# A change to a kernel

A Trainium2 kernel in Tile. Each change is traced through the code before it is run; then its result is given, and at the end why.

## The inputs

From the reference program:

~~~python
D_MODEL = 1024
BATCH = 1
SEQ = 512
DEPTH = 1
MIX_WIDTH = D_MODEL
NSA_WIDTH = MIX_WIDTH // 2
NSA_HEAD_DIM = 64
NSA_HEADS = NSA_WIDTH // NSA_HEAD_DIM
NSA_KV_HEADS = 2
NSA_GROUP = NSA_HEADS // NSA_KV_HEADS
NSA_KV_WIDTH = NSA_KV_HEADS * NSA_HEAD_DIM
CMP_STRIDE = 16
CMP_BLOCK = 2 * CMP_STRIDE
CMP_HIDDEN = 4 * NSA_HEAD_DIM
SEL_BLOCK = 64
N_SELECT = 16
WINDOW = 512
Q_BLOCK = 128
FORCED_SCORE = 1.0e4
MLSTM_WIDTH = MIX_WIDTH - NSA_WIDTH
MLSTM_HEADS = 4
MLSTM_V_DIM = MLSTM_WIDTH // MLSTM_HEADS
MLSTM_QK_DIM = MLSTM_V_DIM // 2
MLSTM_QK_WIDTH = MLSTM_HEADS * MLSTM_QK_DIM
MLSTM_CHUNK = 64
CONV_WIDTH = 4
REL_BUCKETS = 32
REL_MAX_DISTANCE = 128
MEM_TOKENS = 256
XATTN_HEADS = 4
XATTN_HEAD_DIM = D_MODEL // XATTN_HEADS
D_FF = -(-8 * D_MODEL // (3 * 256)) * 256
NORM_EPS = 1e-6
NEG_INF = -1.0e30
IN_WIDTH = sum(IN_SIZES)
IN_OFFSETS = tuple(int(o) for o in np.cumsum(IN_SIZES)[:-1])
DEPTH_2 = 2
N_A = DEPTH_2 // 2
N_B = DEPTH_2 - N_A
N_HEADS = 16
def setup_inputs(seed=0):
    out = dict(first_inputs(seed))
    for name, value in second_inputs(seed + 1).items():
        if name != "x":
            out[name + "_2"] = value
    return out
def setup_inputs(seed=0):
    import zlib
    import numpy as np
    out = dict(_drawn_inputs(seed))
    spreads = {}
    factors = {'cmp_pos_k': 8.0,
     'cmp_pos_v': 6.615,
     'conv_b': 5.522,
     'mlstm_norm': 3.57,
     'mix_norm_post': 3.404,
     'xattn_norm_pre': 4.263,
     'mem_norm': 2.747,
     'xattn_norm_post': 4.194,
     'ffn_norm_pre': 3.757,
     'ffn_norm_post': 5.925,
     'ffn1_norm_2': 8.0,
     'mix_norm_2': 8.0,
     'ffn2_norm_2': 8.0,
     'conv_b_pw1_2': 59.51,
     'conv_b_dw_2': 53.205,
     'conv_ln_g_2': 45.592,
     'conv_ln_b_2': 64.0,
     'conv_b_pw2_2': 61.584,
     'kv_norm_2': 26.468,
     'final_norm_2': 8.698}
    for name, (base, spread) in spreads.items():
        noise = np.random.default_rng([zlib.crc32(name.encode()), seed]).standard_normal(out[name].shape)
        drawn = base * np.exp(spread * noise) if base else spread * noise
        out[name] = __import__('jax').numpy.asarray(drawn.astype(out[name].dtype))
    for name, factor in factors.items():
        out[name] = (out[name] * factor).astype(out[name].dtype)
    return out
~~~

## The kernel

This version passes the check below. Parts that the changes do not touch are left out, as marked.

~~~python
import math
from contextlib import ExitStack
import numpy as np
import concourse.bass as bass
import concourse.tile as tile
from concourse import mybir
from concourse._compat import with_exitstack
F32 = mybir.dt.float32
F32R = mybir.dt.float32r
AF = mybir.ActivationFunctionType
ALU = mybir.AluOpType
P = 128
S = 512
D = 1024
KT = D // P
NT = S // P
DFF = 2816
FT = DFF // P
FH = FT // 2
MEM = 256
NEG = -1.0e30
FLOOR = 1.0e29
NSA_H = 8
BUCKETS = 32
CMP_N = 31
BW = 640
WB = (3, 4)
XORDER = "Q0 Q1 Q2 P3 Q3 P4 S0 P5 S1 V0 Q4 Q5 P6 S2 V1 Q6 P7 Q7 S3 V2 V3"
WHOLE = slice(0, S)
HALVES = (slice(0, S // 2), slice(S // 2, S))
VECS = [
    ("mix_norm_pre", 8), ("mix_norm_post", 8), ("xattn_norm_pre", 8), ("mem_norm", 8),
    ("xattn_norm_post", 8), ("ffn_norm_pre", 8), ("ffn_norm_post", 8),
    ("ffn1_norm_0", 8), ("ffn1_norm_1", 8), ("mix_norm_0", 8), ("mix_norm_1", 8),
# ... lines 35 to 43 left out
VW = _o
@with_exitstack
def kernel_body(ctx: ExitStack, tc: tile.TileContext, t: dict, out: bass.AP, stop=None):
    nc = tc.nc
    const = ctx.enter_context(tc.tile_pool(name="const", bufs=1))
    act_p = ctx.enter_context(tc.tile_pool(name="act_p", bufs=1))
    wp = ctx.enter_context(tc.tile_pool(name="wp", bufs=3))
    dramp = ctx.enter_context(tc.tile_pool(name="dramp", bufs=1, space=bass.MemoryType.DRAM))
    uid = [0]
    def nm(s):
        uid[0] += 1
        return f"{s}_{uid[0]}"
    psum = ctx.enter_context(tc.tile_pool(name="psum", bufs=1, space=bass.MemoryType.PSUM))
    banks = {"mm": 2, "sc": 3, "tr": 2, "po": 1}
    turn = {"mm": ["mm"], "at": ["sc"]}
    def ps_tile(tag):
        return psum.tile([P, 512], F32, tag=tag, bufs=banks[tag], name=nm(tag))
    def next_tile(kind):
        turn[kind].append(turn[kind].pop(0))
        return ps_tile(turn[kind][-1])
    def mm_tile():
        return next_tile("mm")
    def at_tile():
        return next_tile("at")
    def f32(ap):
        return ap.bitcast(F32)
    vec = const.tile([P, VW], F32, name="vec")
    nc.scalar.dma_start(vec, t["vecs"])
    def load_x():
        xa = act_p.tile([P, KT, S], F32, name=nm("x"), tag="x")
        return xa, [xa[:, j] for j in range(KT)]
    xa, x = load_x()
    w_first = None
    for j in range(KT):
        nc.sync.dma_start(x[j], t["xT"][j * P : (j + 1) * P, :])
        if j == 0:
            w_first = wp.tile([P, D], F32, tag="wraw", bufs=WB[0], name="w_first")
            nc.sync.dma_start(w_first, t["w_in_f"][0])
    ident = const.tile([P, P], F32, name="ident")
    nc.scalar.dma_start(ident, t["ident"])
    tri = const.tile([P, P], F32, name="tri")
    nc.scalar.dma_start(tri, t["tri"])
    t_strict = const.tile([P, P], F32, name="t_strict")
    nc.scalar.dma_start(t_strict, t["tri_strict"])
    ones = const.tile([P, P], F32, name="ones")
    nc.vector.memset(ones, 1.0)
    nhalf = const.tile([P, 4], F32, name="nhalf")
    nc.gpsimd.memset(nhalf, -0.5)
    def v(name, j):
        o = VOFF[name] + j
        return vec[:, o : o + 1]
    def split(src, hi, lo, scale=None):
        if scale is None:
            nc.scalar.activation(hi, src, AF.Copy)
            nc.vector.tensor_tensor(lo, src, f32(hi), ALU.subtract)
        else:
            nc.scalar.activation(hi, src, AF.Copy, scale=scale)
            nc.vector.scalar_tensor_tensor(lo, src, scale, f32(hi), ALU.mult, ALU.subtract)
    def load_w(ap, width, raw=None):
        if raw is None:
            raw = wp.tile([P, width], F32, tag="wraw", bufs=WB[0], name=nm("wraw"))
            nc.sync.dma_start(raw, ap)
        hi = wp.tile([P, width], F32R, tag="whi", bufs=WB[1], name=nm("whi"))
        lo = wp.tile([P, width], F32R, tag="wlo", bufs=WB[1], name=nm("wlo"))
        split(raw, hi, lo)
        return hi, lo
    def mm3(ps, lh, ll, rh, rl, start, stop):
        nc.tensor.matmul(ps, lh, rh, start=start, stop=False)
        nc.tensor.matmul(ps, lh, rl, start=False, stop=False)
        nc.tensor.matmul(ps, ll, rh, start=False, stop=stop)
    def proj(ps, w, xs, ts=WHOLE):
        hi, lo = w
        for k in range(KT):
            sl = slice(k * P, (k + 1) * P)
            mm3(ps[:, ts], hi[:, sl], lo[:, sl], xs[k][0][:, ts], xs[k][1][:, ts], k == 0, k == KT - 1)
    def square_acc(src, j, state, ts=WHOLE, apart=False, eng=nc.gpsimd):
        if j == KT - 1 and apart:
            if "last" not in state:
                state["last"] = act_p.tile([P, S], F32, tag="sqlast", name=nm("sqlast"))
            nc.scalar.activation(state["last"][:, ts], src[:, ts], AF.Square)
            return
        sq = act_p.tile([P, S], F32, tag="sq", bufs=2, name=nm("sq"))
        nc.scalar.activation(sq[:, ts], src[:, ts], AF.Square)
        if j == 0:
            state["first"] = sq
        elif j == 1:
            state["acc"] = act_p.tile([P, S], F32, tag="sqacc", name=nm("sqacc"))
            eng.tensor_tensor(state["acc"][:, ts], state["first"][:, ts], sq[:, ts], ALU.add)
        else:
            eng.tensor_tensor(state["acc"][:, ts], state["acc"][:, ts], sq[:, ts], ALU.add)
    def inv_rms(state, eps=1e-6, ts=WHOLE, psum_only=False):
        if not state:
            for j in range(KT):
                square_acc(x[j], j, state, eng=nc.vector)
        w = ts.stop - ts.start
        n = w // P
        pr = at_tile()
        accs = [state[k] for k in ("acc", "last") if k in state]
        for a, acc in enumerate(accs):
            for i in range(n):
                c = ts.start + i * P
                nc.tensor.matmul(pr[:, 4 * a + i : 4 * a + i + 1], acc[:, c : c + P], ones[:, 0:1], start=True, stop=True)
        ms = act_p.tile([P, 4], F32, tag="ms", bufs=2, name=nm("ms"))
        nc.vector.tensor_scalar(ms[:, :n], pr[:, :n], 1.0 / D, eps, ALU.mult, ALU.add)
        if len(accs) == 2:
            nc.vector.scalar_tensor_tensor(ms[:, :n], pr[:, 4 : 4 + n], 1.0 / D, ms[:, :n], ALU.mult, ALU.add)
        rt = act_p.tile([P, 4], F32, tag="rt", bufs=3, name=nm("rt"))
        nc.gpsimd.tensor_tensor(rt[:, :n], ms[:, :n], nhalf[:, :n], ALU.pow)
        pb = at_tile()
        for i in range(n):
            nc.tensor.transpose(pb[:, i * P : (i + 1) * P], rt[:, i : i + 1].to_broadcast([P, P]), ident)
        if psum_only:
            return rt, pb[:, :w]
        rb = act_p.tile([P, w], F32, tag="rb", bufs=2, name=nm("rb"))
        nc.vector.tensor_copy(rb, pb[:, :w])
        return rt, rb
    def split_x(j, gname):
        h = act_p.tile([P, S], F32R, tag=f"xh{j}", name=nm(f"xh{j}"))
        lo = act_p.tile([P, S], F32R, tag=f"xl{j}", name=nm(f"xl{j}"))
        split(x[j], h, lo, v(gname, j))
        return h, lo
    def post_norm_add(y, state, nxt):
        st2, xs = {}, []
        for j in range(KT):
            xs.append([act_p.tile([P, S], F32R, tag=f"x{q}{j}", name=nm(f"x{q}{j}")) for q in "hl"])
        def step(ts):
            _, rb = inv_rms(state, ts=ts, psum_only=True)
            for j in range(KT):
                nc.vector.tensor_tensor(y[j][:, ts], y[j][:, ts], rb, ALU.mult)
                nc.gpsimd.tensor_tensor(x[j][:, ts], x[j][:, ts], y[j][:, ts], ALU.add)
                split(x[j][:, ts], xs[j][0][:, ts], xs[j][1][:, ts], v(nxt, j))
        return xs, st2, step
    def ffn(fp, xs, st, wg, wu, wd, out_cb, head=0, tail=0, step=None):
        r = []
        def up(p, pg, pu):
            if not r:
                r.append(inv_rms(st)[1])
            rb = r[0]
            gr = fp.tile([P, S], F32, tag="gr", bufs=2, name=nm("gr"))
            nc.vector.tensor_tensor(gr, pg, rb, ALU.mult)
            nc.scalar.activation(gr, gr, AF.Silu)
            su = fp.tile([P, S], F32, tag="su", bufs=2, name=nm("su"))
            nc.vector.tensor_tensor(su, pu, rb, ALU.mult)
            nc.vector.tensor_tensor(su, su, gr, ALU.mult)
            hh = fp.tile([P, S], F32R, tag=f"hh{p}", name=nm("hh"))
            hl = fp.tile([P, S], F32R, tag=f"hl{p}", name=nm("hl"))
            split(su, hh, hl)
            return hh, hl
        def down(half, n, ws, pd, h, ts=WHOLE):
            for k in range(FH):
                hi, lo = ws[k // 6]
                sl = slice(k % 6 * P, (k % 6 + 1) * P)
                mm3(pd[:, ts], hi[:, sl], lo[:, sl], h[k][0][:, ts], h[k][1][:, ts], k == 0, k == FH - 1)
        for half in range(2):
            h = []
            nh = 0 if half else head
            ws = [(load_w(wg[n], D), load_w(wu[n], D)) for n in range(nh)]
            pss = [(mm_tile(), at_tile()) for n in range(nh)]
            for ts in HALVES:
                for n in range(nh):
                    for q in range(2):
                        proj(pss[n][q], ws[n][q], xs, ts)
            for p in range(FH):
                n = half * FH + p
                if p < nh:
                    pg, pu = pss[p]
                else:
                    g = load_w(wg[n], D)
                    u = load_w(wu[n], D)
                    pg = mm_tile()
                    proj(pg, g, xs)
                    pu = at_tile()
                    proj(pu, u, xs)
                h.append(up(p, pg, pu))
            def load_down(n):
                return [load_w(wd[half, n][:, a * P : b * P], (b - a) * P) for a, b in ((0, 6), (6, FH))]
            nt = tail if half else 0
            for n in range(KT - nt):
                pd = mm_tile() if n % 2 else at_tile()
                down(half, n, load_down(n), pd, h)
                out_cb(half, n, pd, WHOLE)
            ws = {n: load_down(n) for n in range(KT - nt, KT)}
            pds = {n: mm_tile() if n % 2 else at_tile() for n in ws}
            for ts in HALVES:
                for n in ws:
                    down(half, n, ws[n], pds[n], h, ts)
                    out_cb(half, n, pds[n], ts)
                if nt and step:
                    step(ts)
    def linear_out(xs, w, cb, tail=0, step=None):
        for n in range(KT - tail):
            wt = load_w(w[n], D)
            ps = mm_tile() if n % 2 else at_tile()
            proj(ps, wt, xs)
            cb(n, ps, WHOLE)
        ws = {n: load_w(w[n], D) for n in range(KT - tail, KT)}
        pss = {n: mm_tile() if n % 2 else at_tile() for n in ws}
        for ts in HALVES:
            for n in ws:
                proj(pss[n], ws[n], xs, ts)
                cb(n, pss[n], ts)
            if step:
                step(ts)
    def dump():
        for j in range(KT):
            nc.sync.dma_start(out[j * P : (j + 1) * P, :], x[j])
    def open_pool(name, side, **kw):
        st_ = ExitStack()
        return st_, st_.enter_context(tc.tile_pool(name=name, bufs=1, side=side, **kw))
    raw0 = []
    xs, st = [], {}
    for j in range(KT):
        xs.append(split_x(j, "mix_norm_pre"))
        if j == 0:
            raw0.append(load_w(None, D, w_first))
    for j in range(KT):
        square_acc(x[j], j, st, apart=True)
    rt, rb = inv_rms(st)
    yn_s, yn = open_pool("yn", "left")
    ml_s, mp = open_pool("ml", "left")
    na_s, na = open_pool("na", "right")
    cmp_s, cq = open_pool("cq", "right")
    def feat(i):
        w = raw0.pop() if raw0 else load_w(t["w_in_f"][i], D)
        ps = mm_tile()
        proj(ps, w, xs)
        return ps
    cmpx = {}
    for i, nme in enumerate(("kc", "vc")):
        ps = feat(i)
        X = cq.tile([P, 2, 544], F32, name=f"X{nme}")
        nc.gpsimd.memset(X[:, :, 496:544], 0.0)
        nc.vector.tensor_tensor(X[0:64, 0, 0:512], ps[0:64], rb[0:64], ALU.mult)
        nc.vector.tensor_tensor(X[64:128, 1, 0:511], ps[64:128, 1:512], rb[64:128, 1:512], ALU.mult)
# ... lines 278 to 281 left out
    gsum = mp.tile([P, S], F32, name="gsum")
    nc.vector.tensor_tensor(gsum, ps, rb, ALU.mult)
    gsig = cq.tile([32, S], F32, name="gsig")
    nc.scalar.activation(gsig, gsum[0:32], AF.Sigmoid)
    bq = cq
    relb = bq.tile([BUCKETS + 1, NSA_H], F32, name="relb")
    nc.vector.memset(relb[BUCKETS : BUCKETS + 1, :], NEG)
    nc.scalar.dma_start(relb[0:BUCKETS, :], t["rel_bias_T"])
    onehot = bq.tile([P, 1024], F32, tag="Xh", name="onehot")[0 : BUCKETS + 1, 0:BW]
    nc.scalar.dma_start(onehot, t["onehot"])
    flip = bq.tile([P, 2, 64], F32, tag="hidT", name="flip").rearrange("p a b -> p (a b)")
    nc.scalar.dma_start(flip, t["flip"])
    urow = bq.tile([P, 1024], F32, tag="Xl", name="urow")[0:NSA_H, 0:BW]
    for c in range(2):
        pb = at_tile()
        sl = slice(c * 320, (c + 1) * 320)
        nc.tensor.matmul(pb[:NSA_H, :320], relb, onehot[:, sl], start=True, stop=True)
        nc.vector.tensor_copy(urow[:, sl], pb[:NSA_H, :320])
    uscr = dramp.tile([NSA_H, BW], F32, name="uscr")
    nc.scalar.dma_start(uscr, urow)
    _, T = load_x()
    for h in range(NSA_H):
        b = uscr[h : h + 1, 0:1]
        tf = mp.tile([P, 516], F32, tag=f"smo{h % 4}", name=nm("tf"))[:, :S]
        nc.scalar.dma_start(tf, bass.AP(tensor=b.tensor, offset=b.offset, ap=[[1, P], [1, S]]))
        pf = at_tile()
        nc.tensor.matmul(pf, flip, tf, start=True, stop=True)
        nc.scalar.activation(T[h], pf, AF.Copy, scale=-1.0)
    kz = {}
    for bi, br in enumerate(("slc", "win")):
        ps = feat(3 + bi)
        for kv in range(2):
            z = na.tile([P, S], F32, name=f"kz_{br}{kv}")
            r0, r1 = kv * 64, kv * 64 + 64
            o0, o1 = 64 - kv * 64, 128 - kv * 64
            nc.gpsimd.memset(z[o0:o1], 0.0)
            nc.vector.tensor_tensor(z[r0:r1], ps[r0:r1], rb[r0:r1], ALU.mult)
            kz[br, kv] = z
    qn = []
    for p in range(4):
        ps = feat(5 + p)
        q = na.tile([P, S], F32, name=f"qn{p}")
        nc.vector.scalar_tensor_tensor(q, ps, -0.125, rb, ALU.mult, ALU.mult)
        qn.append(q)
    gtok = na.tile([P, NT, 24], F32, name="gtok")
# ... lines 327 to 330 left out
    kcz = na.tile([P, P], F32, name="kcz")
    nc.gpsimd.memset(kcz, 0.0)
    vbd = na.tile([P, P], F32, name="vbd")
    nc.gpsimd.memset(vbd, 0.0)
    w2 = cq.tile([P, 2, 2, P], F32, name="w2")
    nc.scalar.dma_start(w2, t["cmp_w2"])
    for which, nme in enumerate(("kc", "vc")):
        X = cmpx[nme]
        Xp = cq.tile([P, 16, 2, 32], F32, tag="Xp", name=nm("Xp"))
        po = VOFF["pos_k" if which == 0 else "pos_v"]
        for kv in range(2):
            xa = X[:, kv, 0:1]
# ... lines 343 to 345 left out
        Xh = cq.tile([P, 16, 64], F32R, tag="Xh", name=nm("Xh"))
        Xl = cq.tile([P, 16, 64], F32R, tag="Xl", name=nm("Xl"))
        split(Xp.rearrange("p a b c -> p a (b c)"), Xh, Xl)
        ph = at_tile()
        for c in range(4):
# ... lines 351 to 355 left out
        hid = cq.tile([64, 256], F32, tag="hid", name=nm("hid"))
# ... lines 357 to 360 left out
        hidT = cq.tile([P, 2, 64], F32, tag="hidT", name=nm("hidT"))
        nc.vector.tensor_copy(hidT, pt[:, 0:128].rearrange("p (i c) -> p i c", i=2))
        pc = at_tile()
        if which == 0:
# ... lines 365 to 367 left out
            nc.vector.tensor_copy(kcz[64:128, 32:64], pc[64:128, 32:64])
        else:
            for i in range(2):
                nc.tensor.matmul(pc[0:64, :P], hidT[:, i], w2[:, 1, i], start=i == 0, stop=i == 1)
            nc.vector.tensor_copy(vbd[0:32, 0:64], pc[0:32, 0:64])
            nc.vector.tensor_copy(vbd[32:64, 64:128], pc[32:64, 64:128])
    def token_tiles(chunks, wd, xs_, ntok, cb, ws=None):
        per = 1024 // wd
        ws = ws or [load_w(c, 1024) for c in chunks]
        for i in range(ntok):
            ps = mm_tile()
            ts_ = slice(i * P, (i + 1) * P)
            for k in range(KT):
                hi, lo = ws[k // per]
                sl = slice((k % per) * wd, (k % per + 1) * wd)
                mm3(ps[:, :wd], xs_[k][0][:, ts_], xs_[k][1][:, ts_], hi[:, sl], lo[:, sl], k == 0, k == KT - 1)
            cb(i, ps[:, :wd])
    vnsa = na.tile([P, NT, 256], F32, name="vnsa")
    token_tiles([t["w_in_v"][c] for c in range(2)], 256, xs, NT,
                lambda i, ps: nc.scalar.activation(vnsa[:, i], ps, AF.Copy, scale=rt[:, i : i + 1]))
    cmp_s.close()
    nw_s, nw = open_pool("nw", "right")
    ymix = []
    Pc = [nw.tile([P, P], F32, name=f"Pc{i}") for i in range(NT)]
    for i in range(NT):
        nc.gpsimd.memset(Pc[i], 0.0)
    def coef(sums, h, br, floor):
        sc = nw.tile([P, NT], F32, tag="coef", bufs=4, name=nm("coef"))
        if floor:
            nc.vector.tensor_scalar(sums, sums, 1e-30, None, ALU.max)
        nc.vector.reciprocal(sc, sums)
        nc.vector.tensor_tensor(sc, sc, gtok[:, :, 3 * h + br], ALU.mult)
        return sc
    def softmax_rows(ps, bias, ptile, sm, masked):
        nmx = nw.tile([P, 1], F32, tag="nmx", bufs=8, name=nm("nmx"))
        nc.vector.tensor_tensor_reduce(masked, ps, bias, 1.0, FLOOR, ALU.add, ALU.min, nmx)
        nc.scalar.activation(ptile, masked, AF.Exp, bias=nmx, scale=-1.0, accum_out=sm)
    def nsa_cmp(p):
        heads = (p, 4 + p)
        cs_ = [nw.tile([P, NT], F32, tag=f"cs{hx}", bufs=2, name=nm("cs")) for hx in range(2)]
        for i in range(NT):
            n_i = 8 * i + 7
            sc = ps_tile("sc")
            nc.tensor.matmul(sc[:, 0:P], qn[p][:, i * P : (i + 1) * P], kcz, start=True, stop=True)
            for hx, h in enumerate(heads):
                c0 = 415 - 128 * i
                msk = nw.tile([P, 32], F32, tag="cmsk", bufs=4, name=nm("cmsk"))
                softmax_rows(sc[:, 32 * hx : 32 * hx + n_i], T[h][:, c0 : c0 + 16 * (n_i - 1) + 1 : 16],
                             Pc[i][:, 32 * hx : 32 * hx + n_i], cs_[hx][:, i : i + 1], msk[:, :n_i])
        for hx, h in enumerate(heads):
            cf = coef(cs_[hx], h, 0, True)
            for i in range(NT):
                seg = Pc[i][:, 32 * hx : 32 * hx + 32]
                nc.gpsimd.tensor_scalar(seg, seg, cf[:, i : i + 1], 1.0, ALU.mult, ALU.mult)
    def nsa_cmp_out(p):
        po = ps_tile("po")
        ptc = ps_tile("tr")
        for i in range(NT):
            nc.tensor.transpose(ptc[:, i * P : (i + 1) * P], Pc[i], ident)
        PcT = nw.tile([P, S], F32, tag="PcT", name=nm("PcT"))
        nc.vector.tensor_copy(PcT, ptc)
        nc.tensor.matmul(po, vbd, PcT, start=True, stop=False)
        return po
    def nsa_scores(p, bi, hx):
        br, h = ("slc", "win")[bi], p + 4 * hx
        sums = nw.tile([P, NT], F32, tag="sums", bufs=4, name=nm("sums"))
        Ps = []
        for i in range(NT):
            L = (i + 1) * P
            sc = ps_tile("sc")
            nc.tensor.matmul(sc[:, :L], qn[p][:, i * P : (i + 1) * P], kz[br, hx][:, :L], start=True, stop=True)
            pt_ = nw.tile([P, L], F32, tag=f"P{i}", bufs=3, name=nm("P"))
            softmax_rows(sc[:, :L], T[h][:, S - L :], pt_, sums[:, i : i + 1], pt_)
            Ps.append(pt_)
        cf = coef(sums, h, 1 + bi, False)
        for i in range(NT):
            nc.gpsimd.tensor_scalar(Ps[i], Ps[i], cf[:, i : i + 1], 1.0, ALU.mult, ALU.mult)
        return Ps
    def nsa_transpose(hx, Ps):
        pt = nw.tile([P, 1280], F32, tag=f"PT{hx}", name=nm("PT"))
        o = 0
        for js in ((0,), (1,), (2, 3)):
            tr = ps_tile("tr")
# ... lines 451 to 455 left out
            if js[0] == 0:
                nc.vector.tensor_copy(pt[:, o : o + c], tr[:, :c])
            else:
                nc.scalar.activation(pt[:, o : o + c], tr[:, :c], AF.Copy)
            o += c
        return pt
    def nsa_values(po, bi, PT):
        o = 0
        for j in range(NT):
            n = S - j * P
            for hx in range(2):
                c0 = bi * 128 + hx * 64
                nc.tensor.matmul(po[64 * hx : 64 * hx + 64, j * P :], vnsa[:, j, c0 : c0 + 64],
                                 PT[hx][:, o : o + n], start=False, stop=bi == 1 and j == NT - 1)
            o += n
    units = [(p, bi, hx) for p in range(4) for bi in range(2) for hx in range(2)]
    live, PT, po = {}, {}, None
    nsa_cmp(0)
    for u in range(len(units) + 1):
        if u < len(units):
            live[u] = nsa_scores(*units[u])
        if u:
# ... lines 478 to 481 left out
            if hx == 1:
                nsa_values(po, bi, PT)
                if bi == 1:
                    yh = yn.tile([P, S], F32R, name=f"ynh{p}")
                    yl = yn.tile([P, S], F32R, name=f"ynl{p}")
# ... lines 487 to 491 left out
    for c in range(4):
        ps = feat(9 + c)
        u = mp.tile([P, 516], F32, tag="smo3", name=nm("cu"))[:, : 3 + S]
        nc.gpsimd.memset(u[:, 0:3], 0.0)
        nc.vector.tensor_tensor(u[:, 3:], ps, rb, ALU.mult)
        a = mp.tile([P, 516], F32, tag=f"smo{c % 2}", name=nm("ca"))[:, :S]
# ... lines 498 to 501 left out
        if c < 2:
            zs = []
            for hf in range(2):
                z = mp.tile([P, S], F32, name=f"qm{c}{hf}")
# ... lines 506 to 510 left out
        else:
            z = mp.tile([P, S], F32, name=f"km{c}")
            nc.scalar.activation(z, a, AF.Silu, bias=v("conv_b", c))
            qkm.append(z)
    vml = mp.tile([P, NT, 4, 130], F32, name="vml")
# ... lines 516 to 522 left out
    for h in range(4):
        ps = feat(13 + h)
        z = mp.tile([P, 516], F32, tag=f"smo{h}", name=nm("smo"))[:, :S]
# ... lines 526 to 530 left out
    kmem = [kvm.tile([P, MEM], F32, name=f"kmem{n}") for n in range(KT)]
    vmem = [kvm.tile([P, D], F32, name=f"vmem{i}") for i in range(2)]
    mm_s, mq = open_pool("mq", "right")
    mst, ms_ = {}, []
    for j in range(KT):
        mt = mq.tile([P, MEM], F32, tag="memT", bufs=3, name=nm("memT"))
        nc.scalar.dma_start(mt, t["memT"][j * P : (j + 1) * P, :])
        if j % 2 == 0:
            h2 = act_p.tile([P, 2, MEM], F32R, tag=f"xh{j // 2}", name=nm("memh"))
            l2 = act_p.tile([P, 2, MEM], F32R, tag=f"xl{j // 2}", name=nm("meml"))
# ... lines 541 to 546 left out
    ig = lp.tile([4, S], F32, name="ig")
    fg = lp.tile([4, S], F32, name="fg")
# ... lines 549 to 551 left out
    ab = lp.tile([4, S], F32, name="ab")
# ... lines 553 to 556 left out
    Fc = lp.tile([4, S], F32, name="Fc")
    nc.vector.tensor_tensor_scan(Fc, ones[0:4, 0:1].to_broadcast([4, S]), fg, 0.0, ALU.mult, ALU.add)
    nc.vector.tensor_tensor(ig, ig, Fc, ALU.subtract)
    nM = lp.tile([P, S], F32, name="nM")
# ... lines 561 to 564 left out
    pg = ps_tile("tr")
# ... lines 566 to 568 left out
    Gt = lp.tile([P, NT, 4], F32, name="Gt")
    emt = lp.tile([P, NT, 4], F32, name="emt")
# ... lines 571 to 573 left out
    selh = lp.tile([P, 4, P], F32, name="selh")
    nc.gpsimd.memset(selh, 0.0)
    nc.scalar.dma_start(selh[0:4], t["selh"])
    for hp in range(2):
        As = {}
        for h in (2 * hp, 2 * hp + 1):
            pb = ps_tile("tr")
            nc.tensor.matmul(pb, selh[:, h], nM, start=True, stop=True)
            Mb = lp.tile([P, NT, P], F32, tag="Mb", name=nm("Mb"))
            pbv = pb.rearrange("p (i c) -> p i c", i=4)
            nc.vector.tensor_tensor(Mb, pbv, tri.unsqueeze(1).to_broadcast([P, NT, P]), ALU.add)
            for j in range(NT):
                n = S - j * P
                sc = ps_tile("sc")
                nc.tensor.matmul(sc[:, :n], qkm[2 + hp][:, j * P : (j + 1) * P], qkm[hp][h % 2][:, j * P :],
                                 start=True, stop=True)
                W = lp.tile([P, n], F32, tag=f"Wm{h % 2}{j}", name=nm("Wm"))
                nc.scalar.activation(W[:, 0:P], Mb[:, j], AF.Exp, bias=Gt[:, j, h : h + 1])
                if n > P:
                    nc.scalar.activation(W[:, P:], pb[:, (j + 1) * P :], AF.Exp, bias=Gt[:, j, h : h + 1])
                nc.vector.scalar_tensor_tensor(W, sc[:, :n], 0.125, W, ALU.mult, ALU.mult)
                As[h, j] = W
        yt = lp.tile([P, NT, 2, P], F32, tag="yt", name=nm("yt"))
        for i in range(NT):
            pn = ps_tile("sc").rearrange("p (h d) -> p h d", h=2)
# ... lines 599 to 603 left out
            dn = lp.tile([P, 2], F32, tag="dn", bufs=4, name=nm("dn"))
            sq_ = lp.tile([P, 2], F32, tag="sqs", bufs=4, name=nm("sqs"))
            nsq = lp.tile([P, P], F32, tag="nsq", bufs=2, name=nm("nsq"))
# ... lines 607 to 611 left out
            nc.vector.scalar_tensor_tensor(dn, sq_, 1.0 / 128, dn, ALU.mult, ALU.add)
            nc.gpsimd.tensor_tensor(dn, dn, nhalf[:, 0:2], ALU.pow)
            for hx in range(2):
                nc.vector.tensor_scalar(yt[:, i, hx], pn[:, hx, 0:P], dn[:, hx : hx + 1], None, ALU.mult)
        for hx in range(2):
            h = 2 * hp + hx
            nc.scalar.activation(smo[h], smo[h], AF.Sigmoid)
            tr = ps_tile("tr")
# ... lines 620 to 622 left out
            yh = act_p.tile([P, S], F32R, tag=f"xh{4 + h}", name=nm("yh"))
            yl = act_p.tile([P, S], F32R, tag=f"xl{4 + h}", name=nm("yl"))
            split(smo[h], yh, yl, v("mlstm_norm", h))
            ymix.append((yh, yl))
    lp_s.close()
    ml_s.close()
    def mem_keys(n):
        w = load_w(t["w_xk"][n], D)
        ps = mm_tile()
        proj(ps, w, ms_, slice(0, MEM))
        nc.vector.tensor_tensor(kmem[n], ps[:, :MEM], mrb, ALU.mult)
    def mem_values(g, ws=None):
        token_tiles([t["w_xv"][g, c] for c in range(2)], 256, ms_, 2,
                    lambda i, ps: nc.scalar.activation(vmem[i][:, g * 256 : (g + 1) * 256], ps, AF.Copy,
                                                       scale=mrt[:, i : i + 1]), ws)
    for n in range(KT):
        mem_keys(n)
    for g in range(2):
        mem_values(g)
    xa, x = load_x()
    for j in range(KT):
        nc.sync.dma_start(x[j], t["xT"][j * P : (j + 1) * P, :])
    yp_s, yp = open_pool("yp", "left")
    y = [yp.tile([P, S], F32, name=f"y{j}") for j in range(KT)]
    yst = {}
    def y_cb(gname):
        def cb(n, ps, ts):
            square_acc(ps, n, yst, ts, True)
            nc.scalar.activation(y[n][:, ts], ps[:, ts], AF.Copy, scale=v(gname, n))
        return cb
    xs, st, norm = None, None, None
    def mix_step(ts):
        nonlocal xs, st, norm
        if norm is None:
            for g in (2, 3):
                mem_values(g)
            xs, st, norm = post_norm_add(y, yst, "xattn_norm_pre")
        norm(ts)
    linear_out(ymix, t["w_out"], y_cb("mix_norm_post"), 2, mix_step)
    yp_s.close()
    yn_s.close()
    mm_s.close()
    turn.update(mm=["mm", "tr"], at=["sc", "sc", "sc", "po"])
    if stop == "mix":
        dump()
        kv_s.close()
        return
    xp_s, xp = open_pool("xp", "left")
    qp_s, qp = open_pool("qp", "right")
    oh = []
    def x_proj(n):
        if n < head:
            ps = pss[n]
        else:
            wt = load_w(t["w_xq"][n], D)
            ps = mm_tile() if n % 2 else at_tile()
            proj(ps, wt, xs)
        return ps
    def x_query(n, ps):
        d = n % 2
        qf = qp.tile([P, S], F32, tag="qf", bufs=2, name=nm("qf"))
        nc.vector.scalar_tensor_tensor(qf, ps, 1.0 / 16.0, rb, ALU.mult, ALU.mult)
        h = qp.tile([P, S], F32R, tag=f"qxh{d}", bufs=2, name=nm("qxh"))
        lo = qp.tile([P, S], F32R, tag=f"qxl{d}", bufs=2, name=nm("qxl"))
        split(qf, h, lo)
        qx[n] = (h, lo)
    def x_scores(hd):
        km2, prs = [], []
        for d in range(2):
            h = qp.tile([P, MEM], F32R, tag=f"kh{d}", bufs=2, name=nm("kh"))
            lo = qp.tile([P, MEM], F32R, tag=f"kl{d}", bufs=2, name=nm("kl"))
            split(kmem[2 * hd + d], h, lo)
            km2.append((h, lo))
        for i in range(NT):
# ... lines 697 to 701 left out
            st_ = qp.tile([P, 4], F32, tag="xst", bufs=8, name=nm("xst"))
            nc.vector.tensor_reduce(st_[:, 0:1], sc[:, :MEM], mybir.AxisListType.X, ALU.max, negate=True)
            pr = qp.tile([P, MEM], F32, tag="xpr", bufs=8, name=nm("xpr"))
            nc.scalar.activation(pr, sc[:, :MEM], AF.Exp, bias=st_[:, 0:1], accum_out=st_[:, 1:2])
            nc.vector.reciprocal(st_[:, 2:3], st_[:, 1:2])
            nc.gpsimd.tensor_scalar(pr, pr, st_[:, 2:3], 1.0, ALU.mult, ALU.mult)
            prs.append(pr)
        return prs
    def x_values(hd, prs):
        vs_ = []
        for m in range(2):
            h = qp.tile([P, 256], F32R, tag=f"vh{m}", name=nm("vh"))
            lo = qp.tile([P, 256], F32R, tag=f"vl{m}", name=nm("vl"))
            split(vmem[m][:, hd * 256 : hd * 256 + 256], h, lo)
            vs_.append((h, lo))
        pT = []
        for m in range(2):
# ... lines 719 to 721 left out
            h = qp.tile([P, S], F32R, tag=f"pTh{m}", name=nm("pTh"))
            lo = qp.tile([P, S], F32R, tag=f"pTl{m}", name=nm("pTl"))
            split(tr, h, lo)
            pT.append((h, lo))
        for d in range(2):
# ... lines 727 to 731 left out
            h = xp.tile([P, S], F32R, name=f"oh{f}")
            lo = xp.tile([P, S], F32R, name=f"ol{f}")
            split(ps, h, lo)
            oh.append((h, lo))
    qx = {}
    head = 3
    ws = [load_w(t["w_xq"][n], D) for n in range(head)]
    pss = [mm_tile() if n % 2 else at_tile() for n in range(head)]
    for ts in HALVES:
        for n in range(head):
            proj(pss[n], ws[n], xs, ts)
    _, rb = inv_rms(st)
    prs = {}
    for step in XORDER.split():
        k, n = step[0], int(step[1:])
        if k == "P":
# ... lines 748 to 750 left out
        elif k == "S":
            prs[n] = x_scores(n)
        else:
            x_values(n, prs[n])
    qp_s.close()
    yp_s, yp = open_pool("yp2", "right")
    y = [yp.tile([P, S], F32, name=f"yx{j}") for j in range(KT)]
    yst = {}
    xs, st, step = post_norm_add(y, yst, "ffn_norm_pre")
    linear_out(oh, t["w_xo"], y_cb("xattn_norm_post"), 3, step)
    xp_s.close()
    yp_s.close()
    kv_s.close()
    if stop == "xattn":
        dump()
        return
    fs = ExitStack()
    fp = fs.enter_context(tc.tile_pool(name="fp", bufs=1))
    y = [fp.tile([P, S], F32, name=f"yf{j}") for j in range(KT)]
    yst = {}
    def ff_cb(half, n, ps, ts):
        if half == 0:
            nc.scalar.activation(y[n], ps, AF.Copy)
        else:
            nc.vector.tensor_tensor(y[n][:, ts], y[n][:, ts], ps[:, ts], ALU.add)
            square_acc(y[n], n, yst, ts, True)
            nc.scalar.activation(y[n][:, ts], y[n][:, ts], AF.Copy, scale=v("ffn_norm_post", n))
    xs2, st2, step = post_norm_add(y, yst, "ffn1_norm_0")
    ffn(fp, xs, st, t["wg0"], t["wu0"], t["wd0"], ff_cb, 2, 2, step)
    xs, st = xs2, st2
    fs.close()
    if stop == "ffn":
        dump()
        return
    last_add = [None]
    def half_ffn(xs, st, idx, nxt, head=0, tail=0, step=None, ap=False):
        st2, xs2 = {}, []
        def cb(half, n, ps, ts):
            last_add[0] = nc.vector.scalar_tensor_tensor(x[n][:, ts], ps[:, ts], 0.5, x[n][:, ts], ALU.mult, ALU.add)
            if half == 1:
                if nxt is not None:
                    xs2.append(split_x(n, nxt))
                square_acc(x[n], n, st2, ts, ap)
        with tc.tile_pool(name=f"fp{idx}", bufs=1) as fp:
            ffn(fp, xs, st, t[f"wg{idx}"], t[f"wu{idx}"], t[f"wd{idx}"], cb, head, tail,
                step and (lambda ts: step(st2, ts)))
        return xs2, st2
    xs, st = half_ffn(xs, st, 1, "mix_norm_0", head=2)
    if stop == "f1":
        dump()
        return
    rt, rb = inv_rms(st)
    cs = ExitStack()
    cp = cs.enter_context(tc.tile_pool(name="cp", bufs=1))
    conv = []
    macc = cp.tile([P, S], F32, name="macc")
    lst = {}
    dmask = cp.tile([P, 32], F32, name="dmask")
    nc.scalar.dma_start(dmask, t["dmask"])
    wtap = cp.tile([P, KT * 32], F32, name="wtap")
    nc.scalar.dma_start(wtap, t["w_tap"])
    def glu(j):
# ... lines 813 to 818 left out
        gt = cp.tile([P, S], F32, tag="gt", bufs=2, name=nm("gt"))
        nc.vector.tensor_tensor(gt, pg, rb, ALU.mult)
        nc.scalar.activation(gt, gt, AF.Sigmoid, bias=v("b_pw1", KT + j))
        gl = cp.tile([P, 544], F32, tag="gl", bufs=3, name=nm("gl"))
        nc.gpsimd.memset(gl[:, 0:30], 0.0)
        nc.gpsimd.memset(gl[:, 542:544], 0.0)
        nc.vector.tensor_tensor(gl[:, 30:542], pa, rb, ALU.mult)
        nc.vector.scalar_tensor_tensor(gl[:, 30:542], gl[:, 30:542], v("b_pw1", j), gt, ALU.add, ALU.mult)
        if j == KT - 1:
            return (gl,)
        R = cp.tile([P, 4, 540], F32, tag="R", bufs=2, name=nm("R"))
        scr = dramp.tile([P, 544], F32, tag="glscr", bufs=2, name=nm("glscr"))
# ... lines 831 to 836 left out
    def depthwise(j, gl, R):
        G = 5
        wbd = cp.tile([P, 32, 32], F32, tag="wbd", bufs=2, name=nm("wbd"))
# ... lines 840 to 846 left out
        c = cp.tile([P, S], F32, name=f"conv{j}")
        c2 = cp.tile([P, S], F32, tag="c2", bufs=2, name=nm("c2"))
# ... lines 849 to 862 left out
    def last_diagonals(j):
        wdh = cp.tile([P, 31], F32R, name="wdh")
        wdl = cp.tile([P, 31], F32R, name="wdl")
# ... lines 866 to 868 left out
        for k in range(n_pe):
            pair = []
            for q, w in enumerate((wdh, wdl)):
                d_ = cp.tile([P, P], F32R, name=f"dg{q}_{k}")
# ... lines 873 to 876 left out
    def depthwise_last(j, gl, dg):
        glh = cp.tile([P, 542], F32R, name="glh")
        gll = cp.tile([P, 542], F32R, name="gll")
# ... lines 880 to 883 left out
        c = cp.tile([P, S], F32, name=f"conv{j}")
        c2 = cp.tile([P, S], F32, tag="c2", bufs=2, name=nm("c2"))
# ... lines 886 to 891 left out
        pac = cp.tile([P, S], F32, name="pac")
        for k in range(n_pe, n_pe + n_pool):
            pt = cp.tile([P, S], F32, tag="ptap", bufs=3, name=nm("ptap"))
# ... lines 895 to 913 left out
    lm = cp.tile([P, 8], F32, name="lm")
# ... lines 915 to 921 left out
    m2 = cp.tile([P, 4], F32, name="m2")
# ... lines 923 to 925 left out
    pb = at_tile()
# ... lines 927 to 931 left out
    mu = cp.tile([P, S], F32, name="mu")
# ... lines 933 to 936 left out
    for j in range(KT):
# ... lines 938 to 941 left out
        h = act_p.tile([P, S], F32R, tag=f"xh{j}", name=nm("ch"))
        lo = act_p.tile([P, S], F32R, tag=f"xl{j}", name=nm("cl"))
# ... lines 944 to 946 left out
    def pw2_cb(n, ps, ts):
        nc.vector.scalar_tensor_tensor(x[n], ps, v("b_pw2", n), x[n], ALU.add, ALU.add)
        xs2.append(split_x(n, "ffn2_norm_0"))
        square_acc(x[n], n, st2)
# ... lines 951 to 955 left out
    xs, st = half_ffn(xs2, st2, 2, "kv_norm")
# ... lines 957 to 960 left out
    kp = kvs.enter_context(tc.tile_pool(name="kp", bufs=1))
    rt, rb = inv_rms(st)
    ksh = []
    for n in range(KT):
# ... lines 965 to 967 left out
        k_ = kp.tile([P, S], F32, tag=f"ksh{n}", name=f"ksh{n}")
        nc.vector.tensor_tensor(k_, ps, rb, ALU.mult)
        ksh.append(k_)
    vsh = kp.tile([P, NT, D], F32, name="vsh")
# ... lines 972 to 975 left out
    xs = [split_x(j, "ffn1_norm_1") for j in range(KT)]
    xs, st = half_ffn(xs, st, 3, "mix_norm_1")
# ... lines 978 to 981 left out
    rt, rb = inv_rms(st)
    ss = ExitStack()
    sp = ss.enter_context(tc.tile_pool(name="sp", bufs=1))
    at_out = []
    def stick_proj(ps, w, half):
        hi, lo = w
        for k in range(4 * half, 4 * half + 4):
            sl = slice(k * P, (k + 1) * P)
            mm3(ps, hi[:, sl], lo[:, sl], xs[k][0], xs[k][1], k == 0, k == KT - 1)
    def stick_scores(n, hx, ps):
        qz = sp.tile([P, S], F32, tag=f"qz{hx}", bufs=2, name=nm("qz"))
# ... lines 993 to 996 left out
        for i in range(NT):
            L = (i + 1) * P
            sc = mm_tile()
            nc.tensor.matmul(sc[:, :L], qz[:, i * P : (i + 1) * P], ksh[n][:, :L], start=True, stop=True)
            be = sp.tile([P, L], F32, tag=f"be{i}", bufs=2, name=nm("be"))
            ob = sp.tile([P, S + 1], F32, tag="ob", bufs=3, name=nm("ob"))
            rm = sp.tile([P, S], F32, tag="rm", bufs=3, name=nm("rm"))
            dg = sp.tile([P, P], F32, tag="dg", bufs=3, name=nm("dg"))
# ... lines 1005 to 1010 left out
            nc.scalar.activation(be[:, L - P : L], dg, AF.Sigmoid, scale=0.125)
            nc.gpsimd.memset(ob[:, L : L + 1], 1.0)
            nc.vector.tensor_tensor_scan(rm[:, :L][:, ::-1], ob[:, 1 : L + 1][:, ::-1], ob[:, 1 : L + 1][:, ::-1],
                                         1.0, ALU.mult, ALU.bypass)
            nc.gpsimd.tensor_tensor(be, be, rm[:, :L], ALU.mult)
            Ws.append(be)
        return Ws
    def stick_transpose(hx, Ws):
        pt = sp.tile([P, 1280], F32, tag=f"PT{hx}", bufs=1, name=nm("PT"))
        o = 0
        for js in ((0,), (1,), (2, 3)):
# ... lines 1022 to 1027 left out
            if js[0] == 0:
                nc.scalar.activation(pt[:, o : o + c], tr[:, :c], AF.Copy)
            else:
                nc.vector.tensor_copy(pt[:, o : o + c], tr[:, :c])
            o += c
        return pt
    def stick_values(n, PTs):
        po = at_tile()
# ... lines 1036 to 1043 left out
        h = kp.tile([P, S], F32R, tag=f"ksh{n}", name=f"sh{n}")
        lo = sp.tile([P, S], F32R, name=f"sl{n}")
        split(po, h, lo)
        at_out.append((h, lo))
    w = load_w(t["w_q"][0], D)
# ... lines 1049 to 1052 left out
    for u in range(2 * KT + 1):
        n, hx = u // 2, u % 2
        Wn = stick_scores(n, hx, qps if hx == 0 else q_now) if u < 2 * KT else None
        if hx == 0:
            q_now = qps
# ... lines 1058 to 1069 left out
    def wo_cb(n, ps, ts):
        nc.vector.tensor_tensor(x[n], x[n], ps, ALU.add)
        xs2.append(split_x(n, "ffn2_norm_1"))
        square_acc(x[n], n, st2)
    linear_out(at_out, t["w_o"], wo_cb)
    ss.close()
    kvs.close()
    if stop == "stick":
        dump()
        return
    rows = []
    def final(st, ts):
        rows.append(inv_rms(st, ts=ts, psum_only=True)[1])
        if len(rows) < len(HALVES):
            return
        with tc.issue_after(last_add[0].ins):
            for ts, rb in zip(HALVES, rows):
                rs = act_p.tile([P, S], F32, tag="rb", bufs=2, name=nm("rs"))
                nc.scalar.activation(rs[:, ts], rb, AF.Copy)
                for j in range(KT):
                    nc.scalar.activation(x[j][:, ts], x[j][:, ts], AF.Copy, scale=v("final_norm", j))
                    if j in (3, 7):
                        nc.gpsimd.tensor_tensor(x[j][:, ts], x[j][:, ts], rs[:, ts], ALU.mult)
                    else:
                        nc.vector.tensor_tensor(x[j][:, ts], x[j][:, ts], rb, ALU.mult)
                    if j in (3, 7):
                        nc.sync.dma_start(out.rearrange("(j p) s -> p j s", p=P)[:, j - 3 : j + 1, ts],
                                          xa[:, j - 3 : j + 1, ts])
    half_ffn(xs2, st2, 4, None, tail=2, step=final, ap=True)
def _tile_cols(w):
    K, N = w.shape
    return np.ascontiguousarray(w.reshape(K // P, P, N // P, P).transpose(2, 1, 0, 3)).reshape(N // P, P, K)
def _tile_rows(w, per):
    K, N = w.shape
    return np.ascontiguousarray(w.reshape(K // (P * per), per, P, N).transpose(0, 2, 1, 3)).reshape(-1, P, per * N)
def _quarters(w):
    return np.stack([_tile_rows(w[:, g : g + 256], 4) for g in range(0, w.shape[1], 256)])
def _tile_down(w):
    a = w.reshape(2, FH, P, KT, P).transpose(0, 3, 2, 1, 4)
    return np.ascontiguousarray(a).reshape(2, KT, P, FH * P)
def _bucket(d):
    n = np.maximum(d, 0)
    nf = np.maximum(n, 1).astype(np.float32)
    big = 16 + (np.log(nf / np.float32(16)) / np.float32(math.log(8.0)) * np.float32(16)).astype(np.int32)
    return np.where(n < 16, n, np.minimum(big, BUCKETS - 1))
def _layout(i):
# ... lines 1116 to 1135 left out
    for c in range(BW):
        oh[bk[c] if dist[c] >= 0 else BUCKETS, c] = 1.0
    d["onehot"] = oh
    d["rel_bias_T"] = np.ascontiguousarray(i["rel_bias"].T)
# ... lines 1140 to 1171 left out
    def col(a):
        return a.reshape(-1, P).T
    gbias = np.zeros((P, 2), f)
    gbias[32:36, 0], gbias[64:68, 1] = i["mlstm_gate_bias"][0][0], i["mlstm_gate_bias"][0][1]
    vs = {
        "mix_norm_pre": col(i["mix_norm_pre"][0]), "mix_norm_post": col(i["mix_norm_post"][0]),
        "xattn_norm_pre": col(i["xattn_norm_pre"][0]), "mem_norm": col(i["mem_norm"][0]),
        "xattn_norm_post": col(i["xattn_norm_post"][0]), "ffn_norm_pre": col(i["ffn_norm_pre"][0]),
        "ffn_norm_post": col(i["ffn_norm_post"][0]),
# ... lines 1181 to 1194 left out
def kernel(**inputs):
    import concourse.bacc as _bacc
    from concourse.bass_utils import run_bass_kernel_spmd as _run
    arrays = _layout({k: np.asarray(a) for k, a in inputs.items()})
    nc = _bacc.Bacc("TRN2", target_bir_lowering=False, num_devices=1)
    t = {k: nc.dram_tensor(k, a.shape, mybir.dt.from_np(a.dtype), kind="ExternalInput").ap() for k, a in arrays.items()}
    out = nc.dram_tensor("outT", (D, S), F32, kind="ExternalOutput").ap()
    with tile.TileContext(nc, schedule_with_timeline_sim=True) as tc:
        kernel_body(tc, t, out)
    r = _run(nc, [arrays], core_ids=[0])
    return np.ascontiguousarray(np.asarray(r.results[0]["outT"]).T)[None]
~~~

## The check

Each version is built for the chip and then run in the instruction-level simulator with its race detector on. The run must end, and the outputs must be finite and agree with the reference within bounds. A version can fail by a data race, a semaphore race, a deadlock, NaN or inf, wrong values, a read of memory that it has not written, or a refusal by the build. The simulator fills memory that was never written with NaN and refuses most reads of bytes that still belong to an earlier tile. Tile gives a tile its slot at its first write; tiles of one tag take their slots in the order in which the code first writes them, while other ready work may be reordered; a deadlock over slots is found when the kernel is built.

## Change 1, to the kernel above

~~~diff
--- before.py
+++ after.py
@@ -111,11 +111,25 @@
         nc.tensor.matmul(ps, lh, rh, start=start, stop=False)
         nc.tensor.matmul(ps, lh, rl, start=False, stop=False)
         nc.tensor.matmul(ps, ll, rh, start=False, stop=stop)
+    chain = []
+    pe_order = ExitStack()
+    def tick():
+        if chain:
+            chain[0][0] -= 1
+            if chain[0][0] == 0:
+                chain.pop(0)[1]()
+    def order_pe():
+        pe_order.enter_context(tc.manual_schedule(engines={mybir.EngineType.PE}))
+    def free_pe():
+        while chain:
+            chain.pop(0)[1]()
+        pe_order.close()
     def proj(ps, w, xs, ts=WHOLE):
         hi, lo = w
         for k in range(KT):
             sl = slice(k * P, (k + 1) * P)
             mm3(ps[:, ts], hi[:, sl], lo[:, sl], xs[k][0][:, ts], xs[k][1][:, ts], k == 0, k == KT - 1)
+            tick()
     def square_acc(src, j, state, ts=WHOLE, apart=False, eng=nc.gpsimd):
         if j == KT - 1 and apart:
             if "last" not in state:
@@ -135,8 +149,15 @@
         if not state:
             for j in range(KT):
                 square_acc(x[j], j, state, eng=nc.vector)
-        w = ts.stop - ts.start
-        n = w // P
+        sums = rms_sums(state, eps, ts)
+        rt, pb = rms_rows(sums, ts)
+        if psum_only:
+            return rt, pb
+        rb = act_p.tile([P, S], F32, tag="rb", bufs=2, name=nm("rb"))[:, : ts.stop - ts.start]
+        nc.vector.tensor_copy(rb, pb)
+        return rt, rb
+    def rms_sums(state, eps, ts):
+        n = (ts.stop - ts.start) // P
         pr = at_tile()
         accs = [state[k] for k in ("acc", "last") if k in state]
         for a, acc in enumerate(accs):
@@ -149,14 +170,13 @@
             nc.vector.scalar_tensor_tensor(ms[:, :n], pr[:, 4 : 4 + n], 1.0 / D, ms[:, :n], ALU.mult, ALU.add)
         rt = act_p.tile([P, 4], F32, tag="rt", bufs=3, name=nm("rt"))
         nc.gpsimd.tensor_tensor(rt[:, :n], ms[:, :n], nhalf[:, :n], ALU.pow)
+        return rt
+    def rms_rows(rt, ts):
+        n = (ts.stop - ts.start) // P
         pb = at_tile()
         for i in range(n):
             nc.tensor.transpose(pb[:, i * P : (i + 1) * P], rt[:, i : i + 1].to_broadcast([P, P]), ident)
-        if psum_only:
-            return rt, pb[:, :w]
-        rb = act_p.tile([P, w], F32, tag="rb", bufs=2, name=nm("rb"))
-        nc.vector.tensor_copy(rb, pb[:, :w])
-        return rt, rb
+        return rt, pb[:, : n * P]
     def split_x(j, gname):
         h = act_p.tile([P, S], F32R, tag=f"xh{j}", name=nm(f"xh{j}"))
         lo = act_p.tile([P, S], F32R, tag=f"xl{j}", name=nm(f"xl{j}"))
@@ -167,11 +187,15 @@
         for j in range(KT):
             xs.append([act_p.tile([P, S], F32R, tag=f"x{q}{j}", name=nm(f"x{q}{j}")) for q in "hl"])
         def step(ts):
-            _, rb = inv_rms(state, ts=ts, psum_only=True)
-            for j in range(KT):
-                nc.vector.tensor_tensor(y[j][:, ts], y[j][:, ts], rb, ALU.mult)
-                nc.gpsimd.tensor_tensor(x[j][:, ts], x[j][:, ts], y[j][:, ts], ALU.add)
-                split(x[j][:, ts], xs[j][0][:, ts], xs[j][1][:, ts], v(nxt, j))
+            sums = []
+            def finish():
+                _, rb = rms_rows(sums[0], ts)
+                for j in range(KT):
+                    nc.vector.tensor_tensor(y[j][:, ts], y[j][:, ts], rb, ALU.mult)
+                    nc.gpsimd.tensor_tensor(x[j][:, ts], x[j][:, ts], y[j][:, ts], ALU.add)
+                    split(x[j][:, ts], xs[j][0][:, ts], xs[j][1][:, ts], v(nxt, j))
+            chain.append([5, lambda: sums.append(rms_sums(state, 1e-6, ts))])
+            chain.append([5, finish])
         return xs, st2, step
     def ffn(fp, xs, st, wg, wu, wd, out_cb, head=0, tail=0, step=None):
         r = []
@@ -194,6 +218,7 @@
                 hi, lo = ws[k // 6]
                 sl = slice(k % 6 * P, (k % 6 + 1) * P)
                 mm3(pd[:, ts], hi[:, sl], lo[:, sl], h[k][0][:, ts], h[k][1][:, ts], k == 0, k == FH - 1)
+                tick()
         for half in range(2):
             h = []
             nh = 0 if half else head
@@ -203,6 +228,7 @@
                 for n in range(nh):
                     for q in range(2):
                         proj(pss[n][q], ws[n][q], xs, ts)
+            free_pe()
             for p in range(FH):
                 n = half * FH + p
                 if p < nh:
@@ -224,6 +250,8 @@
                 out_cb(half, n, pd, WHOLE)
             ws = {n: load_down(n) for n in range(KT - nt, KT)}
             pds = {n: mm_tile() if n % 2 else at_tile() for n in ws}
+            if nt:
+                order_pe()
             for ts in HALVES:
                 for n in ws:
                     down(half, n, ws[n], pds[n], h, ts)
@@ -238,6 +266,8 @@
             cb(n, ps, WHOLE)
         ws = {n: load_w(w[n], D) for n in range(KT - tail, KT)}
         pss = {n: mm_tile() if n % 2 else at_tile() for n in ws}
+        if tail:
+            order_pe()
         for ts in HALVES:
             for n in ws:
                 proj(pss[n], ws[n], xs, ts)
@@ -381,6 +411,7 @@
                 hi, lo = ws[k // per]
                 sl = slice((k % per) * wd, (k % per + 1) * wd)
                 mm3(ps[:, :wd], xs_[k][0][:, ts_], xs_[k][1][:, ts_], hi[:, sl], lo[:, sl], k == 0, k == KT - 1)
+                tick()
             cb(i, ps[:, :wd])
     vnsa = na.tile([P, NT, 256], F32, name="vnsa")
     token_tiles([t["w_in_v"][c] for c in range(2)], 256, xs, NT,
@@ -654,10 +685,11 @@
     def mix_step(ts):
         nonlocal xs, st, norm
         if norm is None:
+            xs, st, norm = post_norm_add(y, yst, "xattn_norm_pre")
+        norm(ts)
+        if ts == HALVES[0]:
             for g in (2, 3):
                 mem_values(g)
-            xs, st, norm = post_norm_add(y, yst, "xattn_norm_pre")
-        norm(ts)
     linear_out(ymix, t["w_out"], y_cb("mix_norm_post"), 2, mix_step)
     yp_s.close()
     yn_s.close()
@@ -740,6 +772,7 @@
     for ts in HALVES:
         for n in range(head):
             proj(pss[n], ws[n], xs, ts)
+    free_pe()
     _, rb = inv_rms(st)
     prs = {}
     for step in XORDER.split():
@@ -1079,9 +1112,12 @@
         return
     rows = []
     def final(st, ts):
+        if ts == HALVES[0]:
+            sums = []
+            chain.append([5, lambda: sums.append(rms_sums(st, 1e-6, ts))])
+            chain.append([5, lambda: rows.append(rms_rows(sums[0], ts)[1])])
+            return
         rows.append(inv_rms(st, ts=ts, psum_only=True)[1])
-        if len(rows) < len(HALVES):
-            return
         with tc.issue_after(last_add[0].ins):
             for ts, rb in zip(HALVES, rows):
                 rs = act_p.tile([P, S], F32, tag="rb", bufs=2, name=nm("rs"))
@@ -1096,6 +1132,7 @@
                         nc.sync.dma_start(out.rearrange("(j p) s -> p j s", p=P)[:, j - 3 : j + 1, ts],
                                           xa[:, j - 3 : j + 1, ts])
     half_ffn(xs2, st2, 4, None, tail=2, step=final, ap=True)
+    free_pe()
 def _tile_cols(w):
     K, N = w.shape
     return np.ascontiguousarray(w.reshape(K // P, P, N // P, P).transpose(2, 1, 0, 3)).reshape(N // P, P, K)
~~~

### Trace

1. The diff, hunk by hunk.
- `chain`, `tick`, `order_pe`, `free_pe` are new. `proj` now ticks once per k.
- `inv_rms` is cut into `rms_sums` (a `pr` tile, `ms`, `rt`) and `rms_rows` (a `pb` tile). `rb` is allocated at width S and sliced.
- `post_norm_add.step` queues two chain entries of 5 ticks each instead of emitting at once.
- `down` and `token_tiles` tick. `ffn` calls `free_pe()` after its head and `order_pe()` before its tail. `linear_out` calls `order_pe()` before its tail.
- `mix_step` queues the norm before `mem_values(2)` and `mem_values(3)`.
- The x head calls `free_pe()`, and `final` queues its first half.
- PSUM tags touched are `mm` (2 banks), `sc` (3), `tr` (2) and `po` (1). SBUF tags touched include `xh*`, `xl*`, `rb`, `ms` and `rt`.

2. Chain counting. `chain[0][0] -= 1` counts only the first entry, so sums are emitted at tick 5 and finish at tick 10. In the mix tail, `mem_values` gives 2·2·8 = 32 ticks, so both entries for half 0 run within `mem_values(2)`. For half 1 they wait for the x head: tick 5 falls in n=0, tick 10 in n=1 at k=1. Half 1 of `xs` is therefore emitted before the `HALVES[1]` projections read it. In `final`, the second half has 2·11 = 22 ticks, so `rows` holds half 0 before half 1 is appended. The order in `rows` holds.

3. Does the early finish overwrite `ms_`? `memh` uses `xh0..3`, and finish writes the new `xs[0..3]` before later `mem_values` matmuls are traced. These are a new tile of the same tag. Its first write waits for the release of the old tile, after the last `ms_` matmul, and no such matmul waits on the split. `ymix` in `xh4..7` has the same relation. Nothing is overwritten.

4. Weights and mm banks in the mix tail under ordered PE. `whi` has four buffers: two are held by n=6,7 and two by `mem_values(2)`. `mem_values(3)` takes the latter two as they free. `mm` has two banks, one held by n=7, while the other cycles through the token tiles and is emptied by ScalarE. With slots taken from a free pool this progresses.

5. `y` is read by the delayed finish after `yp_s.close()`. The later pools' tiles (`qf`, `gr`, `hh`) are first traced after `free_pe()`, so they follow these reads. How the builder treats a tile used after its pool closes is not shown; no finding rests on that.

6. PSUM rotation: can a norm tile ask for a bank that a head accumulator holds? After `turn.update(... at=["sc", "sc", "sc", "po"])`, `next_tile` returns the popped first entry. Calls 1, 2, 3 are therefore `sc` and call 4 is `po`: every call number divisible by 4 is `po`. The x head allocates n=0 and n=2 (calls 1, 2). Half 1's delayed `pr` and `pb` are calls 3 and 4, now after the update. `inv_rms(st)` takes calls 5 and 6, both `sc`. With n=0 and n=2 holding two `sc` banks, the third serves `pr` and, once `pr` has been read, `pb`. The x head can proceed.

7. Continuing the count through cross-attention. `x_proj` calls `at_tile` for n=4 and n=6 (two calls more, 8 in all without any in left-out lines). The tile lines in `x_scores` and `x_values`, and lines 748-750, are left out. The bodies of `x_scores` and `x_values` run for four heads alike, so any fixed number of calls per head adds a multiple of 4 and leaves the phase unchanged. The position stays 8, modulo 4.

`linear_out(oh, ..., 3, step)`: n=0,2,4 take calls 9, 10, 11, and tail n=6 takes call 12, `po`. Half 0's `pr` and `pb` take 13 and 14, run during the second half's 24 ticks. Half 1's two entries stay in `chain`.

8. `ffn` with `head=2`: `pss = [(mm_tile(), at_tile()) for n in range(nh)]` makes `pu` of n=0 call 15 (`sc`) and `pu` of n=1 call 16 (`po`). The `po` tile of call 12 is done before then. The head projections tick: half 1's `pr` is call 17 and its `pb` call 18, both `sc`. Here n=0's `pu` holds one `sc` bank and two others serve these.

After `free_pe()`, `up(0, ...)` reaches `r.append(inv_rms(st)[1])`. `rms_sums` makes call 19 (`sc`), and `rms_rows` makes call 20, `po`.

9. Who frees `po` for call 20? The tag has one bank, held by `pu` of n=1. Its only reader is `nc.vector.tensor_tensor(su, pu, rb, ALU.mult)` in `up(1, ...)`. That line takes `rb = r[0]`, the SBUF copy of call 20's tile. So the transposes into call 20 wait for the release of n=1's `pu`; that waits for its reader; the reader waits for `rb`; and `rb` waits for those transposes. Reordering on other engines cannot cut this, because each link is a data or slot dependency.

10. Did the old order have the same cycle? There half 1's `pr`, `pb` were emitted before the head tiles and, for the mix, before `turn.update`. The calls were x head 1, 2; norm 3, 4; n=4,6 two more, 6 in all without any in left-out lines; `linear_out` 7, 8, 9 and 10; the two halves' norms 11 to 14; ffn head 15 and 16. `inv_rms(st)` took 17 and 18, both `sc`. Moving the delayed pair between the head tiles and `inv_rms` pushes the latter to 19 and 20, a full rotation after 15 and 16. The collision with `po` is therefore new.

11. Other places. In `final`, four further at tiles follow the n=6 tile, and the one that returns to its rotation place follows its last reader. `half_ffn(..., head=2)` repeats the step 8 arrangement, but the first `ffn` stops before it. `rb` at width S matches the other `rb` tiles, and slicing keeps columns from 0.

12. Weighing. The pool use in step 5 is uncertain. The slot cycle in step 9 follows from the printed rotation and holds on every schedule. It should be met while slots are given out at build, before any value can be wrong. The forecast is a deadlock over the single `po` bank at the first feed-forward head.

Verdict before the run: it deadlocks (chance of passing: 6 in 100).

### Result

The version deadlocked.

~~~text
DeadlockException: Deadlock detected!
Tile po_1138_5564 (needed by I-5565, InstMatmult from kernel.py::178) is waiting for a slot of tag 'po' of pool 'psum' (bufs=1); all of that tag's slots are held by po_1121_5292.
Tile mm_1178_5747 (needed by I-5748, InstMatmult from kernel.py::111) is waiting for a slot of tag 'mm' of pool 'psum' (bufs=2); all of that tag's slots are held by mm_1118_5289, mm_1154_5603.
Tile sc_1179_5772 (needed by I-5773, InstMatmult from kernel.py::111) is waiting for a slot of tag 'sc' of pool 'psum' (bufs=3); all of that tag's slots are held by sc_1119_5290, sc_1155_5628, sc_1167_5700.
Tile tr_1190_5819 (needed by I-5820, InstMatmult from kernel.py::111) is waiting for a slot of tag 'tr' of pool 'psum' (bufs=2); all of that tag's slots are held by tr_1120_5291, tr_1166_5675.
Tile whi_1197_5881 (needed by I-5883, InstActivation from kernel.py::97) is waiting for a slot of tag 'whi' of pool 'wp' (bufs=4); all of that tag's slots are held by whi_1173_5737, whi_1176_5743, whi_1185_5809, whi_1188_5815.
Tile wraw_1211_5957 (needed by I-5958, InstDMACopy from kernel.py::105) is waiting for a slot of tag 'wraw' of pool 'wp' (bufs=3); all of that tag's slots are held by wraw_1196_5879, wraw_1199_5885, wraw_1208_5951.
If the tiles on a line above must be live at the same time, raise bufs= for their tag or give some of them another tag.
  line 1239, in kernel: with tile.TileContext(nc, schedule_with_timeline_sim=True) as tc:
~~~

## Trying a fix

Steps 8 and 9 found it: `po_1138_5564` is `pb` of `inv_rms(st)`, and `po_1121_5292` is `pu` of n=1. A repair must keep norm tiles off a head accumulator's bank, wherever the rotation stands, so both norm allocations take `sc`.

~~~diff
--- before.py
+++ after.py
@@ -159,5 +159,5 @@
     def rms_sums(state, eps, ts):
         n = (ts.stop - ts.start) // P
-        pr = at_tile()
+        pr = ps_tile("sc")
         accs = [state[k] for k in ("acc", "last") if k in state]
         for a, acc in enumerate(accs):
@@ -174,5 +174,5 @@
     def rms_rows(rt, ts):
         n = (ts.stop - ts.start) // P
-        pb = at_tile()
+        pb = ps_tile("sc")
         for i in range(n):
             nc.tensor.transpose(pb[:, i * P : (i + 1) * P], rt[:, i : i + 1].to_broadcast([P, P]), ident)
~~~

Each head holds at most two `sc` banks, so the third serves `pr` and then `pb`. In `final`, the kept row, the n=6 tile and `pr` fit in three. The rotation no longer advances for norms: cross-attention keeps the failing version's phase, and up to `glu` sixteen fewer calls restore the original's. Left-out allocations and the delayed reads of `y` after its pool closes remain risks, but the deadlock should go. Chance of passing: 80 in 100.

The patched version passed the check.

The run confirms that the slot wait is gone and the results hold in the simulator; the patched version was not run on a chip. The patch cures the fault and keeps every delayed norm, but gives up `po` for norm tiles. The `pr` and `pb` hunks were not tested apart. "A repair must" is too strong: two rotation calls fewer would also put this `pb` on `sc`. The later `half_ffn` head is covered too.

## Why change 1 failed

The rule comes from the code's rotation and the slot message: a tile cannot wait for a one-slot tag whose holder is released only after that tile's own result is read.

Before the change the `ffn` head took calls 15 and 16, and `inv_rms` took 17 and 18, both `sc`. These are four calls in a row, so in any phase only one of them is `po`. Delaying the `ffn` pair past the head only reorders calls, and by itself leaves `inv_rms` at 17 and 18.

The two added calls come from the mix norm's second half. It stays in `chain` past `turn.update(...)`, so its `pr` and `pb` now count in the four-step rotation, where before they were drawn while `at` was `["sc"]`.

The patched version takes norm tiles from `sc` directly. The phase then no longer decides their bank, and a third `sc` slot is left beside the accumulators of each head.

On a chip. The build stops while the instructions are being ordered, so no program exists and nothing reaches a chip.

The trace in hindsight. Steps 8 and 9 decided it.

False: step 10, "Moving the delayed pair between the head tiles and `inv_rms` pushes the latter to 19 and 20". With that move alone the head would be 13 and 14, the pair 15 and 16, and `inv_rms` still 17 and 18. The two extra calls are the mix pair, emitted after `turn.update`.

Step 7 rested on left-out lines; the reported `po` pair confirms its phase. Call numbers after cross-attention, here and in the section above, leave out any calls in those lines, so only their value modulo 4 counts. Step 5's doubt is settled by the patched version, which still reads `y` after `yp_s.close()` in the mix and in cross-attention, and passes. Step 11's repeat in `half_ffn` is real for the failing version: 36 calls on, a multiple of 4. In the patched version `pu` of n=1 there is call 40, again `po`, but the norm tiles no longer ask for that bank.

To carry over. When a change adds, removes or moves tile requests that draw from a rotating tag list, recount the rotation from its last reset, and check that no tile lands on a tag whose every slot is held by a tile that can be released only after that very tile's result is read.
